# A change to a kernel

A Trainium2 kernel in raw Bass. Each change is traced through the code before it is run; then its result is given, and at the end why.

## The inputs

From the reference program:

~~~python
D_MODEL = 1024
BATCH = 1
SEQ = 512
DEPTH = 2
SSM_WIDTH = D_MODEL // 2
SSM_GROUP = 16
SSM_GROUPS = SSM_WIDTH // SSM_GROUP
SSM_STATE = 64
POOL_WIDTH = D_MODEL // 2
POOL_WINDOWS = (2, 4, 8, 16)
POOL_GROUP = POOL_WIDTH // len(POOL_WINDOWS)
HEAD_DIM = 64
N_HEADS = (D_MODEL // 2) // HEAD_DIM
N_KV_HEADS = 2
GQA_GROUP = N_HEADS // N_KV_HEADS
ATTN_WIDTH = N_HEADS * HEAD_DIM
KV_WIDTH = N_KV_HEADS * HEAD_DIM
BRANCH_WIDTH = D_MODEL // 2
N_BRANCH = 3
CMP_BLOCK = 32
CMP_STRIDE = 16
CMP_HIDDEN = 256
SEL_BLOCK = 64
SEL_TOP = 16
WINDOW = 512
Q_BLOCK = 64
ROPE_THETA = 10000.0
FF_HIDDEN = -(-8 * D_MODEL // (3 * 256)) * 256
DEEPNORM_ALPHA = (2 * DEPTH) ** 0.25
DEEPNORM_BETA = (8 * DEPTH) ** -0.25
LN_EPS = 1e-5
NEG = -1e30
IN_SIZES = (SSM_WIDTH, POOL_WIDTH, ATTN_WIDTH) + (KV_WIDTH,) * 6 + (3 * N_HEADS, N_BRANCH * D_MODEL)
IN_WIDTH = sum(IN_SIZES)
IN_OFFSETS = tuple(sum(IN_SIZES[:i + 1]) for i in range(len(IN_SIZES) - 1))
~~~

The reference program's inputs, by name, type and shape:

~~~text
x: float32 [1, 512, 1024]
positions: int32 [1, 512]
w_in: float32 [2, 1024, 5400]
ssm_a_re: float32 [2, 32, 64]
ssm_a_im: float32 [2, 32, 64]
ssm_log_dt: float32 [2, 32]
ssm_b_re: float32 [2, 32, 64, 16]
ssm_b_im: float32 [2, 32, 64, 16]
ssm_c_re: float32 [2, 32, 16, 64]
ssm_c_im: float32 [2, 32, 16, 64]
ssm_d: float32 [2, 512]
ssm_w_glu: float32 [2, 512, 1024]
pool_w: float32 [2, 4, 128, 128]
pool_scale: float32 [2, 512]
cmp_pos: float32 [2, 2, 32, 64]
cmp_w1: float32 [2, 2, 2048, 256]
cmp_b1: float32 [2, 2, 256]
cmp_w2: float32 [2, 2, 256, 64]
w_branch: float32 [2, 3, 512, 1024]
w_out: float32 [2, 1024, 1024]
ln_g: float32 [2, 2, 1024]
ln_b: float32 [2, 2, 1024]
ffn_w_in: float32 [2, 1024, 5632]
ffn_w_out: float32 [2, 2816, 1024]
~~~

## The kernel

This version passes the check below. Parts that the changes do not touch are left out, as marked.

~~~python
import math
from contextlib import ExitStack
import numpy as np
import concourse.bass as bass
from concourse import mybir
D, S, L, P = 1024, 512, 2, 128
KD = D // P
FF = 2816
KF = FF // P
HD, CH, NCMP, CSTR = 64, 256, 31, 16
SG, SC, SN = 32, 16, 64
TAP, NCH = 8, S // 8
GP = SG // 2
# ... lines 14 to 25 left out
OA2 = OA1 + NA1
OB1 = OA2 + NA2
OB2 = OB1 + 4 * NB1
OGL = OB2 + 4 * NB2
# ... lines 30 to 34 left out
ACT_OUTS = OGL
# ... lines 36 to 52 left out
def build_program(nc, wstream, w1s, smalls, norms, consts, xin, pos, out):
    f32, f32r, i32 = mybir.dt.float32, mybir.dt.float32r, mybir.dt.int32
    ACT = mybir.ActivationFunctionType
    ALU = mybir.AluOpType
# ... lines 57 to 65 stand in the diff
        n = 1
        for d in shape[1:]:
            n *= d
        used[name] = (at, at + n)
        return nc.alloc_sbuf_tensor_at(name, shape, dt, offset=base + 4 * at)
    top = [0]
    def own(name, shape, dt=f32):
        n = 1
        for d in shape[1:]:
            n *= d
        n = -(-n // 8) * 8
        t = place(name, top[0], shape, dt)
        top[0] += n
        return t
# ... lines 80 to 86 left out
    big_at = top[0]
# ... lines 88 to 99 left out
    upool = place("upool", big_at + 20480, [P, 4, S])
# ... lines 101 to 110 left out
    toep = own("toep", [P, 8, P])
# ... lines 112 to 114 left out
    kct = own("kct", [P, NCMP])
    vct = own("vct", [32, 2, HD])
# ... lines 117 to 123 stand in the diff
        nonlocal at
        t = place(name, at, shape)
        at += -(-int(np.prod(shape[1:])) // 8) * 8
        return t
    eph = more("eph", [P, 2, GP, NCH])
    r8m = more("r8m", [P, GP, NCH])
    lam = more("lam", [P, 2, 9, GP])
    php = more("php", [P, 2, 9, GP])
# ... lines 132 to 143 stand in the diff
    gsc = more("gsc", [P, 2, 4, NCH])
    y8 = more("y8", [P, 8, NCH])
    assert at <= big_at + 6144
    yfm = place("yfm", big_at + 6144, [P, 4, S])
    at = xf_at
    vmat = more("vmat", [P, 2, 4, TAP * SC])
    vt = more("vt", [P, 2, 4, P])
    wmat = more("wmat", [P, 2, 4, 9 * SC])
    u8 = more("u8", [P, 8, NCH])
    assert at <= xf_at + 4096
    at = big_at + 8192
    toep_b = more("toep_b", [P, 8, P])
# ... lines 156 to 164 stand in the diff
    zpm = more("zpm", [P, 2, 2, S // 2])
    z2 = more("z2", [P, 2, 2, S // 2])
    zb = more("zb", [P, 2, 16, 2, NCMP])
    assert at <= ys_at + 4096
    hid = place("hid", big_at + 20480, [P, 4, 2 * NCMP])
    hgt = place("hgt", big_at + 20480 + 256, [P, 4, 2 * NCMP])
    hidt = place("hidt", big_at + 20480 + 1536, [P, CH])
    rt1 = place("rt1", big_at + 20480 + 512, [P, S])
    rt2 = place("rt2", big_at + 20480 + 1024, [P, S])
    at = big_at + 12288
    prob = more("prob", [P, 3, 2, S])
# ... lines 176 to 183 left out
    pla = place("pla", xf_at, [P, 4, S])
    plb = place("plb", xf_at + 2048, [P, 4, S])
# ... lines 186 to 199 left out
    with ctx:
        ps = ctx.enter_context(nc.psum_tensor("ps", [P, 8, S], f32))
        def sem(name):
            return ctx.enter_context(nc.semaphore(name))
        raw_loaded = [sem("raw_loaded_even"), sem("raw_loaded_odd")]
        hi_ready, lo_ready, slab_done = sem("hi_ready"), sem("lo_ready"), sem("slab_done")
        act_out_freed, dve_out_freed = sem("act_out_freed"), sem("dve_out_freed")
# ... lines 207 to 211 left out
        toep_zero = sem("toep_zero")
        qgate_psum, qgate_copied, qgate_tok, qgate_tanh = (sem(n) for n in ("qgate_psum", "qgate_copied", "qgate_tok", "qgate_tanh"))
        krot_psum, krot_done = sem("krot_psum"), sem("krot_done")
        vtok_psum, vtok_ready = sem("vtok_psum"), sem("vtok_ready")
        z_perm, z_ready = sem("z_perm"), sem("z_ready")
        z2_in = [sem("z2_keys_in"), sem("z2_values_in")]
        hid_tok, hid_copied, hid_psum, hid_biased, hid_ready = (
            sem(n) for n in ("hid_tok", "hid_copied", "hid_psum", "hid_biased", "hid_ready"))
# ... lines 220 to 228 stand in the diff
        cs_psum, cs_shift, cs_exp, cs_ready, cs_tpsum, cs_tready = (sem(n) for n in ("cs_psum", "cs_shift", "cs_exp", "cs_ready", "cs_tpsum", "cs_tready"))
        s_psum, s_max, s_exp, s_ratio, p_sel, p_win, s_tpsum, pt_sel, pt_win, o_psum, o_hi, o_ready = (
            sem(n) for n in ("s_psum", "s_max", "s_exp", "s_ratio", "p_sel", "p_win", "s_tpsum", "pt_sel", "pt_win", "o_psum", "o_hi", "o_ready"))
        pool_ready, mix_psum, mix_hi, mix_ready = sem("pool_ready"), sem("mix_psum"), sem("mix_hi"), sem("mix_ready")
        glu_tanh, glu_raw, glu_hi, glu_ready = sem("glu_tanh"), sem("glu_raw"), sem("glu_hi"), sem("glu_ready")
        mg_tanh, mg_raw, mg_hi, mg_ready = sem("mg_tanh"), sem("mg_raw"), sem("mg_hi"), sem("mg_ready")
        r_ready, rt_psum, stats_done, var_ready, sd_ready, ln_bc, ln_psum, ln_norm, ln_x = (
            sem(n) for n in ("r_ready", "rt_psum", "stats_done", "var_ready", "sd_ready", "ln_bc", "ln_psum", "ln_norm", "ln_x"))
        ff_tanh, ff_raw, ff_hi, ff_ready = sem("ff_tanh"), sem("ff_raw"), sem("ff_hi"), sem("ff_ready")
# ... lines 238 to 241 left out
        def smv(name, *shape):
            a, b = SM[name]
            v = sm[:, a:b]
            if len(shape) == 2:
                v = v.rearrange("p (a b) -> p a b", a=shape[0])
            return v
# ... lines 248 to 253 stand in the diff
            shape[axis] = n
            return v.to_broadcast(shape)
# ... lines 256 to 269 left out
        def _(pool):
            def wait(signal, value):
                pool.drain()
                pool.wait_ge(signal, value)
                pool.tensor_tensor(carry[:, 0:1], carry[:, 1:2], carry[:, 1:2], ADD)
            pool.dma_start(cn[:, :], consts).then_inc(consts_in, 16)
            pool.dma_start(nrm[:, :, :], norms).then_inc(consts_in, 16)
            pool.dma_start(kro[:, 0, :].bitcast(i32), pos.partition_broadcast(P)).then_inc(consts_in, 16)
# ... lines 278 to 330 stand in the diff
                for i, (blk, k) in enumerate(blocks):
# ... lines 332 to 346 left out
            with pe.Fori(0, L) as l:
                hl_ = l * (NSLAB // 2)
                ao = l * ACT_OUTS
# ... lines 350 to 368 left out
                def a2_slab(i):
                    x_slab(hl_ + (OA2 + i - i % 2) // 2, i % 2, i % 2, act_out_freed, ao + OA2 + (i + 1))
# ... lines 371 to 386 left out
                def s5_mats(b, j):
                    if j:
                        pe.wait_ge(ka_copied, b)
                    pe.wait_ge(mats_ready, b + 1)
                    for q in range(2):
                        for g in range(4):
                            m = pe.transpose(ps[:, 4 + q, P * g:P * g + P], vmat[:, q, g, :], ident)
                    m.then_inc(vt_psum, 1)
                    for g in range(4):
                        for q in range(2):
                            for par in range(2):
                                rows = slice(64 * par, 64 * par + 64)
                                m = pe.matmul(ps[0:SC, 2 + par, P * g:P * g + P], bch[rows, q, g, :], wmats[j % 2][rows, q, g, 0:P],
                                              start=q == 0, stop=q == 1)
# ... lines 401 to 424 stand in the diff
                        for par in range(2):
                            pe.matmul(o(gp, par), tp[:, 2 * gp + par, :], u[:, 2 * gp + par, :], start=gp == 0, stop=False)
                    for gp in range(4):
                        for q in range(2):
                            for par in range(2):
                                rows = slice(64 * par, 64 * par + 64)
                                m = pe.matmul(o(gp, par), wm[rows, q, gp, SC:9 * SC], hst[rows, q, gp, 0:NCH], start=False,
                                              stop=gp == 3 and q == 1)
# ... lines 433 to 448 stand in the diff
                    for m2 in range(2):
                        pe.matmul(ps[64 * h:64 * h + 64, 6, 0:NCMP], w2[:, m2, :], hgt[:, m2, NCMP * h:NCMP * h + NCMP],
                                  start=m2 == 0, stop=m2 == 1)
                for h in range(2):
                    for m2 in range(2):
# ... lines 454 to 462 stand in the diff
                    if j < 3:
# ... lines 464 to 471 left out
                with pe.Fori(0, 4) as j:
# ... lines 473 to 483 left out
                    for kv in range(2):
                        rows = slice(64 * kv, 64 * kv + 64)
# ... lines 486 to 615 left out
        def _(act):
# ... lines 617 to 635 left out
            for g in range(4):
                act.wait_ge(x_in[g], 16)
                act.activation(xh[:, 2 * g:2 * g + 2, :], xf[:, 2 * g:2 * g + 2, :], ACT.Copy).then_inc(x_hi, 1)
# ... lines 639 to 641 left out
            act.activation(sin_t[:, :], sin_t[:, :], ACT.Sin)
# ... lines 643 to 648 stand in the diff
                    slab_out(hl_ + i // 2, i % 2)
                    act.activation(pa[:, i, :], ps[:, i % 2, :], ACT.Copy).then_inc(act_out_freed, 1)
                a1_split(0)
                act.wait_ge(small_in, l * 16 + 16)
                act.activation(st[:, 0, :], smv("ldt"), ACT.Exp).then_inc(dt_ready, 1)
# ... lines 654 to 661 left out
                act.activation(php[:, 0, 1, :], st[:, 3, :], ACT.Sin).then_inc(sincos_ready, 1)
                for i in range(2, NA1):
# ... lines 664 to 671 stand in the diff
                def a2_split(i):
# ... lines 673 to 708 stand in the diff
                    slab_out(hl_ + OB1 // 2, i)
                    if i % 2 == 0:
                        act.activation(upool[:, i // 2, :], ps[:, 0, :], ACT.Copy).then_inc(act_out_freed, 1)
# ... lines 712 to 718 stand in the diff
                    x = act.activation(hid[:, i, :], ps[:, 6 + i // 2, 2 * NCMP * (i % 2):2 * NCMP * (i % 2) + 2 * NCMP], ACT.Identity, bias=b1[:, i:i + 1])
# ... lines 720 to 744 stand in the diff
                    split_hi(h, 1)
                    slab_out(h, 0)
                    act.wait_ge(q_ready, b + 1)
                    act.activation(qraw[:, :], ps[:, 0, :], ACT.Copy, scale=SCALE).then_inc(act_out_freed, 1)
                    def gate(c):
                        slab_out(h, c)
                        act.activation(gates[:, ds(j * 3 + (3 + c), 1), :].rearrange("p a n -> p (a n)"), ps[:, c % 2, :], ACT.Tanh, scale=0.5)\
                           .then_inc(act_out_freed, 1)
# ... lines 753 to 843 left out
        def _(dve):
# ... lines 845 to 849 left out
            def tt(o, a, b, op):
                return dve.tensor_tensor(o, a, b, op)
            def cmul(orr, oi, ar, ai, br, bi, t1, t2, conj=False, neg_i=False):
                tt(t1, ar, br, MUL)
                tt(t2, ai, bi, MUL)
                dve.drain()
                tt(orr, t1, t2, ADD if conj else SUB)
                dve.drain()
                tt(t1, ar, bi, MUL)
                tt(t2, ai, br, MUL)
                dve.drain()
                if neg_i:
                    return dve.scalar_tensor_tensor(oi, t1, -1.0, t2, MUL, SUB)
                return tt(oi, t1, t2, SUB if conj else ADD)
# ... lines 864 to 886 left out
            def gelu(y, t, n):
                tt(t, y, y, MUL)
                dve.drain()
                dve.tensor_scalar(t, t, GELU_A, 1.0, MUL, ADD)
                dve.drain()
                tt(t, t, y, MUL).then_inc(gelu_arg, 1)
                dve.wait_ge(gelu_tanh, n + 1)
                return dve.scalar_tensor_tensor(t, t, 1.0, y, ADD, MUL)
# ... lines 895 to 949 left out
            with dve.Fori(0, L) as l:
                hl_ = l * (NSLAB // 2)
                ao = l * ACT_OUTS
                def a1_lo(i):
                    split_lo(hl_ + i // 2, i % 2 + 1)
# ... lines 955 to 958 left out
                tt(st[:, 2, :], aim, st[:, 0, :], MUL)
                dve.drain()
# ... lines 961 to 981 stand in the diff
                dve.drain()
                tt(st[:, 6, :], st[:, 6, :], st[:, 7, :], ADD)
                dve.drain()
                dve.reciprocal(st[:, 6, :], st[:, 6, :])
# ... lines 986 to 1011 stand in the diff
                dve.wait_ge(rope_done, 1)
                for n, i in enumerate((2, 0, 1)):
# ... lines 1014 to 1019 left out
                    else:
                        v = "p (m e) -> p m e"
                        tt(zpm[:, 0, :, :].rearrange("p e m -> p m e"), rt1[:, :].rearrange(v, e=2), rt2[:, :].rearrange(v, e=2), ADD)\
                            .then_inc(krot_done, 1)
                    dve.drain()
                    if i == 2:
                        dve.memset(tiny[:, 0:1], 0.0).then_inc(z_perm, 1)
                def a2_lo(i):
# ... lines 1028 to 1066 stand in the diff
                def add_skip(b):
                    dve.wait_ge(ka_copied, b + 1)
# ... lines 1069 to 1076 stand in the diff
                        x = tt(zb[:, j, 8 * a:8 * a + 8, :, :], z2[:, j, :, 8 * a:8 * a + 8 * NCMP].rearrange("p h (n t) -> p t h n", t=8),
# ... lines 1078 to 1102 stand in the diff
                    sr, si = (srot[:, q, :, :].rearrange("p g n -> p (g n)") for q in range(2))
                    temps = [x[:, a:a + 256] for x in (ta, tb) for a in (0, 256)]
                    cmul4(sr, si, er, ei, xs[0], xs[1], temps, conj=True, taken=x_state_taken)
                    dve.drain()
                    for q in range(2):
                        dve.tensor_tensor_scan(gsc[:, q, :, :].rearrange("p g n -> p (g n)"), r8m[:, g4, :].rearrange("p g n -> p (g n)"),
                                               srot[:, q, :, :].rearrange("p g n -> p (g n)"), 0.0, MUL, ADD)
                    dve.drain()
                    if j:
                        dve.wait_ge(y_psum, b)
                    v3 = "p (g n) -> p g n"
# ... lines 1114 to 1154 stand in the diff
                    split_lo(h, 1)
                    split_lo(h, 2)
                    dve.wait_ge(q_rot_psum, b + 1)
                    tt(qt1[:, :], qraw[:, :], cos_t[:, :], MUL)
                    tt(qt2[:, :], ps[:, 6, :], sin_t[:, :], MUL)
                    dve.drain()
                    tt(qro[:, :], qt1[:, :], qt2[:, :], ADD).then_inc(q_ready, 1)
                    dve.wait_ge(yfm_in, (l + 1) * 64)
                    gelu(yfm[:, ds(j, 1), :].rearrange("p a n -> p (a n)"), ygt[:, :], l * 5 + j + 1).then_inc(ygelu_ready, 1)
                    split_lo(h, 3)
                    dve.wait_ge(ys_hi, b + 1)
                    o = ysl[:, ds(j, 1), :].rearrange("p a (n t) -> p (a n) t", t=TAP)
                    dve.scalar_tensor_tensor(o, ygt[:, :].rearrange("p (t n) -> p n t", n=NCH), 0.5,
                                             ysh[:, ds(j, 1), :].rearrange("p a (n t) -> p (a n) t", t=TAP).bitcast(f32), MUL, SUB).then_inc(ys_ready, 1)
# ... lines 1169 to 1351 left out
        br = [w_br[l, 0], w_br[l, 1], w_br[l, 2][heads]]
# ... lines 1353 to 1416 left out
    icnt = np.zeros((4, 16), f)
    for g in range(4):
        icnt[g] = 1.0 / np.minimum(np.arange(16) + 1, 2 << g)
# ... lines 1420 to 1437 left out
~~~

## The check

Each version is built for the chip and then run in the instruction-level simulator with its race detector on. The run must end, and the outputs must be finite and agree with the reference within bounds. A version can fail by a data race, a semaphore race, a deadlock, NaN or inf, wrong values, a read of memory that it has not written, or a refusal by the build. The simulator fills memory that was never written with NaN and refuses most reads of bytes that still belong to an earlier tile. The race detector takes semaphore waits and drains, with what follows from them, as order. Queue order serves between TensorE's matmuls and transposes, except in the row-tile case below; on another engine it does not order a compute instruction's write after an earlier compute instruction's read, whatever the distance. It also counts as data races, when nothing orders them, two engines on one PSUM bank and 32-partition quadrant, reads included; two matmuls from different row tiles of one tiling mode into one bank and quadrant; and two Pool instructions in which different Q7 cores both read or both write the same 16 partitions, the cores being counted from each operand's start partition. A wait on an engine's compute instruction covers its earlier compute instructions. Most reads of SBUF or PSUM bytes last written under another tensor's name are refused, padding included.

## Change 1, to the kernel above

~~~diff
--- before.py
+++ after.py
@@ -57,9 +57,9 @@
     AX = mybir.AxisListType
     ds = bass.ds
     ADD, SUB, MUL, MAX, MIN = ALU.add, ALU.subtract, ALU.mult, ALU.max, ALU.min
-    scr_u = nc.dram_tensor("scratch_u", (SC, 8, TAP, NCH), f32).ap()
-    scr_y = nc.dram_tensor("scratch_y", (SC, TAP, 8, NCH), f32).ap()
-    scr_k = nc.dram_tensor("scratch_k", (SC, 8, 2 * P), f32).ap()
+    scr_u = nc.dram_tensor("scratch_u", (4, SC, 8, TAP, NCH), f32).ap()
+    scr_y = nc.dram_tensor("scratch_y", (4, SC, TAP, 8, NCH), f32).ap()
+    scr_k = nc.dram_tensor("scratch_k", (4, SC, 8, 2 * P), f32).ap()
     base = -(-nc.sbuf_base // 32) * 32
     used = {}
     def place(name, at, shape, dt=f32):
@@ -117,7 +117,7 @@
     gq = own("gq", [P, 4, 24])
     tiny = own("tiny", [P, 64])
     carry = own("carry", [1, 8])
-    ubl_b = own("ubl_b", [P, TAP, NCH])
+    ptb = own("ptb", [P, 576])
     pa = place("pa", big_at + 8192, [P, 10, S])
     at = big_at + 8192 + 10 * S
     def more(name, shape):
@@ -132,12 +132,13 @@
     coef = more("coef", [P, 2, GP])
     rp = more("rp", [P, 9, GP])
     st = more("st", [P, 16, GP])
-    ubl = more("ubl", [P, TAP, NCH])
+    u8_c = more("u8_c", [P, 8, NCH])
     hst = more("hst", [P, 2, 4, NCH + 1])
     bch = more("bch", [P, 2, 4, SC])
     ta = more("ta", [P, 576])
     tb = more("tb", [P, 576])
-    gqt = more("gqt", [P, S])
+    gqt = place("gqt", at, [P, S])
+    pta = more("pta", [P, 576])
     assert at <= big_at + 20480, at - big_at
     at = big_at + 4096
     srot = more("srot", [P, 2, 4, NCH])
@@ -156,9 +157,9 @@
     wmat_b = more("wmat_b", [P, 2, 4, 9 * SC])
     u8_b = more("u8_b", [P, 8, NCH])
     assert at <= big_at + 8192 + 6 * S
-    toeps, wmats, u8s = (toep, toep_b), (wmat, wmat_b), (u8, u8_b)
+    u8_d = place("u8_d", big_at + 8192 + 6 * S, [P, 8, NCH])
+    toeps, wmats, u8s = (toep, toep_b), (wmat, wmat_b), (u8, u8_b, u8_c, u8_d)
     ygt = place("ygt", used["toep"][0], [P, S])
-    ubls = (ubl, ubl_b)
     kam = place("kam", ys_at, [SC, 8, P])
     skip = place("skip", ys_at + 1024, [SC, 8, SC])
     at = ys_at
@@ -220,9 +221,11 @@
         kc_psum, kc_ready = sem("kc_psum"), sem("kc_ready")
         gelu_arg, gelu_tanh = sem("gelu_arg"), sem("gelu_tanh")
         dt_ready, angle_ready, sincos_ready = (sem(n) for n in ("dt_ready", "angle_ready", "sincos_ready"))
-        ubl_ready, u_stored, u8_in = sem("ubl_ready"), sem("u_stored"), sem("u8_in")
-        mats_ready, vt_psum, vt_ready, ka_psum, ka_copied, ka_ready, k_stored, toep_in = (
-            sem(n) for n in ("mats_ready", "vt_psum", "vt_ready", "ka_psum", "ka_copied", "ka_ready", "k_stored", "toep_in"))
+        lam_ready, coef_ready, eph_ready = (sem(n) for n in ("lam_ready", "coef_ready", "eph_ready"))
+        u_stored, u8_in = sem("u_stored"), [sem("u8_in_%d" % j) for j in range(4)]
+        mats_ready, vt_psum, vt_ready, ka_psum, ka_copied, ka_ready, k_stored, k_zeroed = (
+            sem(n) for n in ("mats_ready", "vt_psum", "vt_ready", "ka_psum", "ka_copied", "ka_ready", "k_stored", "k_zeroed"))
+        toep_in = [sem("toep_in_even"), sem("toep_in_odd")]
         x_state_psum, x_state_taken, h_ready, y_psum, y8_ready, y_stored, yfm_in = (sem(n) for n in ("x_state_psum", "x_state_taken", "h_ready", "y_psum", "y8_ready", "y_stored", "yfm_in"))
         ygelu_ready, ys_hi, ys_ready = sem("ygelu_ready"), sem("ys_hi"), sem("ys_ready")
         q_rot_psum, q_ready = sem("q_rot_psum"), sem("q_ready")
@@ -248,6 +251,13 @@
         def cnv(name):
             a, b = CN[name]
             return cn[:, a:b]
+        def par_c(name, j):
+            return smv(name, GP, SC)[:, 4 * j:4 * j + 4, :]
+        def over(tab, q, n, j):
+            return tab[:, q, 0:n, 4 * j:4 * j + 4].rearrange("p t g -> p g t").unsqueeze(3).to_broadcast([P, 4, n, SC])
+        def taps(x, n):
+            return x.unsqueeze(2).to_broadcast([P, 4, n, SC])
+        v4 = "p (g t c) -> p g t c"
         def bc(ap, axis, n):
             v = ap.unsqueeze(axis)
             shape = list(v.shape)
@@ -278,53 +288,98 @@
             pool.memset(toep[:, :, :], 0.0).then_inc(toep_zero, 1)
             pool.memset(carry[:, :], 0.0).then_inc(toep_zero, 1)
             pool.wait_ge(toep_zero, 2)
-            pool.dma_start(scr_k[:, :, 0:P], toep[0:SC, :, :]).then_inc(k_stored, 16)
+            for j in range(4):
+                pool.dma_start(scr_k[j, :, :, 0:P], toep[0:SC, :, :]).then_inc(k_zeroed, 16)
+            def tt(o, a, b, op):
+                return pool.tensor_tensor(o, a, b, op)
+            def cmul(orr, oi, ar, ai, br, bi, t1, t2, neg_i=False):
+                tt(t1, ar, br, MUL)
+                tt(t2, ai, bi, MUL)
+                pool.drain()
+                tt(orr, t1, t2, SUB)
+                pool.drain()
+                tt(t1, ar, bi, MUL)
+                tt(t2, ai, br, MUL)
+                pool.drain()
+                if neg_i:
+                    return pool.scalar_tensor_tensor(oi, t1, -1.0, t2, MUL, SUB)
+                return tt(oi, t1, t2, ADD)
             with pool.Fori(0, L) as l:
                 wait(mix_ready, l * 4 + 1)
                 pool.dma_start(sm[:, :], smalls[ds(l, 1), :, :].rearrange("a p n -> p (a n)")).then_inc(small_in, 16)
                 wait(dve_out_freed, l * DVE_OUTS + 4)
                 for j in range(2):
                     pool.dma_start(w1[:, j, :], w1s[ds(l * 2 + j, 1), :, :].rearrange("a p n -> p (a n)")).then_inc(w1_in[j], 16)
-                for n, j in enumerate((1, 0)):
-                    wait(z_perm, l * 2 + (n + 1))
-                    for e in range(2):
-                        for h in range(2):
-                            pool.dma_start(z2[64 * e:64 * e + 64, j, h, :], zpm[64 * h:64 * h + 64, j, e, :]).then_inc(z2_in[j], 16)
-                def store_u(b, j):
-                    wait(ubl_ready, b + 1)
-                    if j == 1:
-                        wait(u8_in, b * 16)
-                    pool.dma_start(scr_u.rearrange("c g t n -> g c (t n)"), ubls[j % 2][:, :, :].rearrange("p t n -> p (t n)")).then_inc(u_stored, 16)
-                def load_u(b, j):
-                    wait(u_stored, b * 16 + 16)
-                    pool.dma_start(u8s[j % 2][:, :, :], scr_u.rearrange("c g t n -> t (c g) n")).then_inc(u8_in, 16)
-                def build_toep(b, j):
-                    wait(ka_ready, b + 1)
-                    if j == 1:
-                        wait(toep_in, b * 16)
-                    pool.dma_start(scr_k[:, :, P:2 * P], kam[:, :, :]).then_inc(k_stored, 16)
-                    wait(k_stored, b * 16 + 32)
-                    rows = scr_k.rearrange("c g x -> (c g) x")
-                    src = bass.AP(tensor=rows.tensor, offset=SC, ap=[[SC, TAP], [2 * P, SC * 8], [1, P]])
-                    pool.dma_start(toeps[j % 2][:, :, :], src).then_inc(toep_in, 16)
-                def move_y(b, j):
-                    wait(y8_ready, b + 2)
+                wait(sincos_ready, l + 1)
+                pool.memset(php[:, 0, 0, :], 1.0)
+                pool.memset(php[:, 1, 0, :], 0.0)
+                pool.memset(eph[:, 0, :, 0:1], 1.0)
+                pool.memset(eph[:, 1, :, 0:1], 0.0)
+                for w in (1, 2, 4):
+                    lo, n = slice(1, w + 1), slice(w + 1, 2 * w + 1)
+                    pr, pi = bc(php[:, 0, w, :], 1, w), bc(php[:, 1, w, :], 1, w)
+                    cmul(php[:, 0, n, :], php[:, 1, n, :], php[:, 0, lo, :], php[:, 1, lo, :], pr, pi, lam[:, 0, lo, :], lam[:, 1, lo, :])
+                    pool.drain()
+                tt(lam[:, 0, :, :], php[:, 0, :, :], rp[:, :, :], MUL)
+                tt(lam[:, 1, :, :], php[:, 1, :, :], rp[:, :, :], MUL).then_inc(lam_ready, 1)
+                pool.tensor_copy(eph[:, :, :, 1], php[:, :, 8, :])
+                pool.drain()
+                w = 1
+                while 2 * w < NCH:
+                    cmul(st[:, 12, :], st[:, 13, :], eph[:, 0, :, w], eph[:, 1, :, w], eph[:, 0, :, w], eph[:, 1, :, w], st[:, 14, :], st[:, 15, :])
+                    pool.drain()
+                    w *= 2
+                    old, new = slice(0, w), slice(w, 2 * w)
+                    cmul(eph[:, 0, :, new], eph[:, 1, :, new], eph[:, 0, :, old], eph[:, 1, :, old],
+                         bc(st[:, 12, :], 2, w), bc(st[:, 13, :], 2, w), r8m[:, :, 0:w], r8m[:, :, w:2 * w])
+                    pool.drain()
+                pool.tensor_copy(r8m[:, :, :], bc(rp[:, 8, :], 2, NCH))
+                pool.drain()
+                pool.memset(r8m[:, :, 0:1], 0.0).then_inc(eph_ready, 1)
+                def mats(b, j):
                     if j:
-                        wait(yfm_in, b * 16)
-                    pool.dma_start(scr_y.rearrange("c t g n -> t c (g n)"), y8[:, :, :].rearrange("p g n -> p (g n)")).then_inc(y_stored, 16)
-                    wait(y_stored, b * 16 + 16)
-                    pool.dma_start(yfm[:, j:j + 1, :].rearrange("p a (t n) -> p (a t) n", n=NCH), scr_y.rearrange("c t g n -> g (c t) n")).then_inc(yfm_in, 16)
-                for j in range(2):
-                    store_u(l * 4 + j, j)
-                    load_u(l * 4 + j, j)
-                for j in range(2):
-                    build_toep(l * 4 + j, j)
+                        wait(ka_psum, b)
+                    t1, t2 = pta[:, 0:64].rearrange("p (g c) -> p g c", g=4), ptb[:, 0:64].rearrange("p (g c) -> p g c", g=4)
+                    cmul(bch[:, 0, :, :], bch[:, 1, :, :], bc(coef[:, 0, 4 * j:4 * j + 4], 2, SC), bc(coef[:, 1, 4 * j:4 * j + 4], 2, SC),
+                         par_c("bre", j), par_c("bim", j), t1, t2)
+                    pool.drain()
+                    t1, t2 = pta[:, 0:512].rearrange(v4, g=4, c=SC), ptb[:, 0:512].rearrange(v4, g=4, c=SC)
+                    cmul(vmat[:, 0, :, :].rearrange("p g (t c) -> p g t c", c=SC), vmat[:, 1, :, :].rearrange("p g (t c) -> p g t c", c=SC),
+                         over(lam, 0, 8, j), over(lam, 1, 8, j), taps(bch[:, 0, :, :], 8), taps(bch[:, 1, :, :], 8), t1, t2)
+                    pool.drain()
+                    if j > 1:
+                        wait(y_psum, b - 1)
+                    wm = wmats[j % 2]
+                    t1, t2 = pta[:, :].rearrange(v4, g=4, c=SC), ptb[:, :].rearrange(v4, g=4, c=SC)
+                    cmul(wm[:, 0, :, :].rearrange("p g (t c) -> p g t c", c=SC), wm[:, 1, :, :].rearrange("p g (t c) -> p g t c", c=SC),
+                         over(lam, 0, 9, j), over(lam, 1, 9, j), taps(par_c("cre", j), 9), taps(par_c("cim", j), 9), t1, t2, neg_i=True).then_inc(mats_ready, 1)
+                wait(coef_ready, l + 1)
+                wait(krot_done, l * 3 + 3)
+                wait(z_perm, l * 2 + 2)
+                wait(vtok_psum, l * 2 + 2)
+                wait(qgate_tok, l + 1)
                 for j in range(4):
-                    move_y(l * 4 + j, j)
-                    if j < 2:
-                        store_u(l * 4 + j + 2, j + 2)
-                        load_u(l * 4 + j + 2, j + 2)
-                        build_toep(l * 4 + j + 2, j + 2)
+                    mats(l * 4 + j, j)
+                wait(y_stored, l * 64 + 64)
+                pool.dma_start(yfm[:, 3:4, :].rearrange("p a (t n) -> p (a t) n", n=NCH), scr_y[3].rearrange("c t g n -> g (c t) n")).then_inc(yfm_in, 16)
+                wait(y_psum, l * 4 + 4)
+                wait(act_out_freed, l * ACT_OUTS + 2 + (OB1 + 7))
+                src = upool
+                for k in range(4):
+                    w, dst = 1 << k, (pla, plb)[k % 2]
+                    tt(dst[:, k:4, w:S], src[:, k:4, w:S], src[:, k:4, 0:S - w], ADD)
+                    pool.tensor_copy(dst[:, k:4, 0:w], src[:, k:4, 0:w])
+                    pool.drain()
+                    src = dst
+                for g in range(4):
+                    w = 2 << g
+                    v = (pla, plb)[g % 2][:, g, :]
+                    ic = cnv("icnt")[:, 16 * g:16 * g + w]
+                    tt(v[:, 0:w], v[:, 0:w], ic, MUL)
+                    pool.scalar_tensor_tensor(v[:, w:S], v[:, w:S], 1.0 / w, upool[:, g, w:S], MUL, SUB)
+                    pool.drain()
+                    x = tt(v[:, 0:w], v[:, 0:w], upool[:, g, 0:w], SUB)
+                x.then_inc(pool_ready, 1)
         @block.tensor
         def _(pe):
             def products(bank, slot, blocks, hi, lo, first=True, last=True):
@@ -401,24 +456,22 @@
                     m.then_inc(ka_psum, 1)
                 def s5_states(b, j):
                     pe.wait_ge(vt_ready, b + 1)
-                    pe.wait_ge(u8_in, b * 16 + 16)
+                    pe.wait_ge(u8_in[j], (l + 1) * 16)
                     if j:
                         pe.wait_ge(x_state_taken, b)
                     for q in range(2):
                         for g in range(8):
                             par, gp = g % 2, g // 2
                             m = pe.matmul(ps[64 * par:64 * par + 64, 1, (4 * q + gp) * NCH:(4 * q + gp + 1) * NCH],
-                                          vt[:, q, gp, 64 * par:64 * par + 64], u8s[j % 2][:, g, :], start=True, stop=True)
+                                          vt[:, q, gp, 64 * par:64 * par + 64], u8s[j][:, g, :], start=True, stop=True)
                     m.then_inc(x_state_psum, 1)
                 def s5_outputs(b, j):
-                    pe.wait_ge(toep_in, b * 16 + 16)
+                    pe.wait_ge(toep_in[j % 2], (l * 2 + (j // 2 + 1)) * 16)
                     pe.wait_ge(h_ready, b + 1)
-                    if j:
-                        pe.wait_ge(y_stored, b * 16)
-                    else:
+                    if j == 0:
                         pe.wait_ge(kc_ready, l + 1)
                     pe.wait_ge(y8_ready, b + 1)
-                    tp, wm, u = toeps[j % 2], wmats[j % 2], u8s[j % 2]
+                    tp, wm, u = toeps[j % 2], wmats[j % 2], u8s[j]
                     def o(gp, par):
                         return ps[:, 6 + par, gp * NCH:(gp + 1) * NCH]
                     for gp in range(4):
@@ -433,16 +486,17 @@
                     m.then_inc(y_psum, 1)
                 def b1_slab(i):
                     x_slab(hl_ + OB1 // 2, i, 5 if i == 7 else 0, act_out_freed, ao + OB1 + i + 2)
+                a2_slab(3)
+                pe.wait_ge(qgate_tanh, l + 1)
                 pe.wait_ge(vtok_ready, l + 1)
-                pe.wait_ge(qgate_tanh, l + 1)
                 pe.wait_ge(hid_copied, l + 1)
-                s5_mats(l * 4, 0)
                 for i in range(2):
                     for j in range(2):
                         rows = slice(64 * j, 64 * j + 2 * NCMP)
                         m = pe.transpose(ps[:, 6 + j, 2 * NCMP * i:2 * NCMP * i + 2 * NCMP], hidt[rows, P * i:P * i + P], ident[rows, rows])
                 m.then_inc(hid_psum, 1)
-                a2_slab(3)
+                s5_mats(l * 4, 0)
+                b1_slab(0)
                 pe.wait_ge(hid_ready, l + 1)
                 w2 = smv("w2", 4, HD)
                 for h in range(2):
@@ -454,9 +508,7 @@
                         m = pe.matmul(ps[0:NCMP, 7, HD * h:HD * h + HD], hgt[:, 2 + m2, NCMP * h:NCMP * h + NCMP], w2[:, 2 + m2, :],
                                       start=m2 == 0, stop=m2 == 1)
                 m.then_inc(kc_psum, 1)
-                pe.wait_ge(act_out_freed, ao + 2 + OA2 + 4)
                 s5_states(l * 4, 0)
-                b1_slab(0)
                 s5_mats(l * 4 + 1, 1)
                 b1_slab(1)
                 for j in range(4):
@@ -643,6 +695,7 @@
             act.activation(cos_t[:, :], cos_t[:, :], ACT.Sin).then_inc(rope_done, 1)
             with act.Fori(0, L) as l:
                 hl_ = l * (NSLAB // 2)
+                ao = l * ACT_OUTS
                 def a1_split(i):
                     split_hi(hl_ + i // 2, i % 2 + 1)
                 def a1_out(i):
@@ -664,8 +717,14 @@
                     a1_out(i)
                     if i < NA1 - 1:
                         a1_split(i + 1)
+                def load_z2(n, j):
+                    act.wait_ge(z_perm, l * 2 + (n + 1))
+                    for e in range(2):
+                        for h in range(2):
+                            act.dma_start(z2[64 * e:64 * e + 64, j, h, :], zpm[64 * h:64 * h + 64, j, e, :]).then_inc(z2_in[j], 16)
                 act.wait_ge(qgate_psum, l + 1)
                 act.activation(gqt[:, :], ps[:, 7, :], ACT.Copy).then_inc(qgate_copied, 1)
+                load_z2(0, 1)
                 act.wait_ge(vtok_psum, l * 2 + 2)
                 act.activation(vtok[:, :, :, :].rearrange("p v t d -> p (v t d)"), ps[:, 2:4, :].rearrange("p b n -> p (b n)"), ACT.Copy)\
                    .then_inc(vtok_ready, 1)
@@ -673,36 +732,64 @@
                     split_hi(hl_ + (OA2 + i - i % 2) // 2, i % 2 + 1)
                 def a2_out(i):
                     slab_out(hl_ + (OA2 + i - i % 2) // 2, i % 2)
-                    act.activation(pa[:, 6 + i, :], ps[:, i % 2, :], ACT.Copy).then_inc(act_out_freed, 1)
+                    for t in range(TAP):
+                        x = act.activation(pa[:, 6 + i, t * NCH:(t + 1) * NCH],
+                                           ps[:, i % 2, :].rearrange("p (n t) -> p t n", t=TAP)[:, TAP - 1 - t, :], ACT.Copy)
+                    x.then_inc(act_out_freed, 1)
+                def store_u(i):
+                    act.wait_ge(act_out_freed, ao + 2 + (OA2 + i + 1))
+                    act.dma_start(scr_u[i].rearrange("c g t n -> g c (t n)"), pa[:, 6 + i, :]).then_inc(u_stored, 16)
+                def load_u(i):
+                    act.wait_ge(u_stored, l * 64 + (16 * i + 16))
+                    act.dma_start(u8s[i][:, :, :], scr_u[i].rearrange("c g t n -> t (c g) n")).then_inc(u8_in[i], 16)
+                def s5_mats(b):
+                    act.wait_ge(vt_psum, b + 1)
+                    act.activation(vt[:, :, :, :].rearrange("p q g n -> p (q g n)"), ps[:, 4:6, :].rearrange("p b n -> p (b n)"), ACT.Copy)\
+                       .then_inc(vt_ready, 1)
+                    act.wait_ge(ka_psum, b + 1)
+                    for par in range(2):
+                        x = act.activation(kam[:, :, :].rearrange("p (g q) n -> p q g n", q=2)[:, par, :, :],
+                                           ps[0:SC, 2 + par, :].rearrange("p (g n) -> p g n", g=4), ACT.Copy)
+                    x.then_inc(ka_copied, 1)
+                def store_k(b, j):
+                    act.wait_ge(ka_ready, b + 1)
+                    act.dma_start(scr_k[j, :, :, P:2 * P], kam[:, :, :]).then_inc(k_stored, 16)
+                def load_toep(b, j):
+                    act.wait_ge(k_stored, b * 16 + 16)
+                    rows = scr_k[j].rearrange("c g x -> (c g) x")
+                    src = bass.AP(tensor=rows.tensor, offset=rows.offset + SC, ap=[[SC, TAP], [2 * P, SC * 8], [1, P]])
+                    act.dma_start(toeps[j % 2][:, :, :], src).then_inc(toep_in[j % 2], 16)
                 a2_split(0)
                 a2_out(0)
+                store_u(0)
+                load_z2(1, 0)
                 a2_split(1)
                 act.wait_ge(qgate_tok, l + 1)
                 act.activation(gq[:, :, :].rearrange("p t c -> p (t c)"), ps[:, 7, 0:96], ACT.Tanh, scale=0.5).then_inc(qgate_tanh, 1)
                 a2_out(1)
+                load_u(0)
+                store_u(1)
                 a2_split(2)
                 a2_out(2)
+                load_u(1)
+                store_u(2)
                 act.wait_ge(hid_tok, l + 1)
                 for j in range(2):
                     rows = slice(64 * j, 64 * j + 2 * NCMP)
                     x = act.activation(hidt[rows, :], ps[rows, 4, 0:CH], ACT.Copy)
                 x.then_inc(hid_copied, 1)
-                def s5_mats(b):
-                    act.wait_ge(vt_psum, b + 1)
-                    act.activation(vt[:, :, :, :].rearrange("p q g n -> p (q g n)"), ps[:, 4:6, :].rearrange("p b n -> p (b n)"), ACT.Copy)\
-                       .then_inc(vt_ready, 1)
-                    act.wait_ge(ka_psum, b + 1)
-                    act.wait_ge(k_stored, b * 16 + 16)
-                    for par in range(2):
-                        x = act.activation(kam[:, :, :].rearrange("p (g q) n -> p q g n", q=2)[:, par, :, :],
-                                           ps[0:SC, 2 + par, :].rearrange("p (g n) -> p g n", g=4), ACT.Copy)
-                    x.then_inc(ka_copied, 1)
                 def s5_outputs(b):
                     act.wait_ge(y_psum, b + 1)
                     for par in range(2):
                         x = act.activation(y8[:, :, :].rearrange("p (g q) n -> p q g n", q=2)[:, par, :, :],
                                            ps[:, 6 + par, 0:4 * NCH].rearrange("p (g n) -> p g n", g=4), ACT.Copy)
                     x.then_inc(y8_ready, 1)
+                def store_y(b, j):
+                    act.wait_ge(y8_ready, b + 2)
+                    act.dma_start(scr_y[j].rearrange("c t g n -> t c (g n)"), y8[:, :, :].rearrange("p g n -> p (g n)")).then_inc(y_stored, 16)
+                def load_y(b, j):
+                    act.wait_ge(y_stored, b * 16 + 16)
+                    act.dma_start(yfm[:, j:j + 1, :].rearrange("p a (t n) -> p (a t) n", n=NCH), scr_y[j].rearrange("c t g n -> g (c t) n")).then_inc(yfm_in, 16)
                 def b1_split(i):
                     split_hi(hl_ + OB1 // 2, i)
                 def b1_out(i):
@@ -712,7 +799,10 @@
                     else:
                         act.activation(gates[:, i // 2, :], ps[:, 5 if i == 7 else 0, :], ACT.Tanh, scale=0.5).then_inc(act_out_freed, 1)
                 a2_split(3)
-                s5_mats(l * 4)
+                a2_out(3)
+                load_u(2)
+                store_u(3)
+                b1_split(1)
                 act.wait_ge(hid_psum, l + 1)
                 b1 = smv("b1")
                 for i in range(4):
@@ -720,25 +810,34 @@
                 x.then_inc(hid_biased, 1)
                 act.wait_ge(gelu_arg, l * 5 + 1)
                 act.activation(hgt[:, :, :], hgt[:, :, :], ACT.Tanh, scale=GELU_B).then_inc(gelu_tanh, 1)
-                a2_out(3)
-                act.wait_ge(kc_psum, l + 1)
-                b1_split(1)
+                s5_mats(l * 4)
+                load_u(3)
+                act.wait_ge(k_zeroed, 64)
+                store_k(l * 4, 0)
                 b1_out(0)
                 b1_split(2)
+                load_toep(l * 4, 0)
                 s5_mats(l * 4 + 1)
+                store_k(l * 4 + 1, 1)
                 b1_out(1)
                 b1_split(3)
+                load_toep(l * 4 + 1, 1)
                 for j in range(4):
-                    s5_outputs(l * 4 + j)
+                    b = l * 4 + j
+                    s5_outputs(b)
+                    store_y(b, j)
                     if j < 3:
                         b1_out(2 * j + 2)
                         b1_split(2 * j + 4)
+                        load_y(b, j)
                     if j < 2:
-                        s5_mats(l * 4 + j + 2)
+                        s5_mats(b + 2)
+                        store_k(b + 2, j + 2)
                     if j < 3:
                         b1_out(2 * j + 3)
                     if j < 2:
                         b1_split(2 * j + 5)
+                        load_toep(b + 2, j + 2)
                 with act.Fori(0, 4) as j:
                     b = l * 4 + j
                     h = hl_ + OB2 // 2 + j * 2
@@ -961,21 +1060,10 @@
                 to_phase(st[:, 2, :], st[:, 3, :], st[:, 4, :]).then_inc(angle_ready, 1)
                 a1_lo(1)
                 a1_lo(2)
-                dve.memset(php[:, 0, 0, :], 1.0)
-                dve.memset(php[:, 1, 0, :], 0.0)
                 dve.memset(hst[:, :, :, 0:1], 0.0)
-                dve.memset(eph[:, 0, :, 0:1], 1.0)
-                dve.memset(eph[:, 1, :, 0:1], 0.0)
-                dve.wait_ge(sincos_ready, l + 1)
-                for w in (1, 2, 4):
-                    lo, n = slice(1, w + 1), slice(w + 1, 2 * w + 1)
-                    pr, pi = bc(php[:, 0, w, :], 1, w), bc(php[:, 1, w, :], 1, w)
-                    cmul(php[:, 0, n, :], php[:, 1, n, :], php[:, 0, lo, :], php[:, 1, lo, :], pr, pi, lam[:, 0, lo, :], lam[:, 1, lo, :])
-                    dve.drain()
-                tt(lam[:, 0, :, :], php[:, 0, :, :], rp[:, :, :], MUL)
-                tt(lam[:, 1, :, :], php[:, 1, :, :], rp[:, :, :], MUL)
-                dve.drain()
                 a1_lo(3)
+                a1_lo(4)
+                dve.wait_ge(lam_ready, l + 1)
                 dve.tensor_scalar(st[:, 5, :], lam[:, 0, 1, :], 1.0, None, SUB)
                 tt(st[:, 6, :], are, are, MUL)
                 tt(st[:, 7, :], aim, aim, MUL)
@@ -986,26 +1074,7 @@
                 cmul(st[:, 8, :], st[:, 9, :], are, aim, st[:, 5, :], lam[:, 1, 1, :], st[:, 10, :], st[:, 11, :], conj=True)
                 dve.drain()
                 tt(coef[:, 0, :], st[:, 8, :], st[:, 6, :], MUL)
-                tt(coef[:, 1, :], st[:, 9, :], st[:, 6, :], MUL)
-                dve.tensor_copy(eph[:, :, :, 1], php[:, :, 8, :])
-                dve.drain()
-                def phasors(w, upto):
-                    while 2 * w < upto:
-                        cmul(st[:, 12, :], st[:, 13, :], eph[:, 0, :, w], eph[:, 1, :, w], eph[:, 0, :, w], eph[:, 1, :, w], st[:, 14, :], st[:, 15, :])
-                        dve.drain()
-                        w *= 2
-                        old, new = slice(0, w), slice(w, 2 * w)
-                        t1 = r8m[:, :, 0:w]
-                        t2 = r8m[:, :, w:2 * w]
-                        cmul(eph[:, 0, :, new], eph[:, 1, :, new], eph[:, 0, :, old], eph[:, 1, :, old],
-                             bc(st[:, 12, :], 2, w), bc(st[:, 13, :], 2, w), t1, t2)
-                        dve.drain()
-                phasors(1, 8)
-                a1_lo(4)
-                phasors(4, NCH)
-                dve.tensor_copy(r8m[:, :, :], bc(rp[:, 8, :], 2, NCH))
-                dve.drain()
-                dve.memset(r8m[:, :, 0:1], 0.0)
+                tt(coef[:, 1, :], st[:, 9, :], st[:, 6, :], MUL).then_inc(coef_ready, 1)
                 dve.wait_ge(act_out_freed, ao + 2 + 4)
                 dve.tensor_copy(zpm[:, 1, :, :].rearrange("p e m -> p m e"), pa[:, 3, :].rearrange("p (m e) -> p m e", e=2)).then_inc(z_perm, 1)
                 a1_lo(5)
@@ -1028,39 +1097,6 @@
                     split_lo(hl_ + (OA2 + i - i % 2) // 2, i % 2 + 1)
                 a2_lo(0)
                 a2_lo(1)
-                def blocks_of(b, j):
-                    if j > 1:
-                        dve.wait_ge(u_stored, b * 16 - 16)
-                    for t in range(TAP):
-                        u = pa[:, j + 6, :].rearrange("p (n t) -> p t n", t=TAP)[:, TAP - 1 - t, :]
-                        x = dve.tensor_copy(ubls[j % 2][:, t, :], u)
-                    x.then_inc(ubl_ready, 1)
-                def par_c(name, j):
-                    return smv(name, GP, SC)[:, 4 * j:4 * j + 4, :]
-                def over(tab, q, n, j):
-                    return tab[:, q, 0:n, 4 * j:4 * j + 4].rearrange("p t g -> p g t").unsqueeze(3).to_broadcast([P, 4, n, SC])
-                def taps(x, n):
-                    return x.unsqueeze(2).to_broadcast([P, 4, n, SC])
-                v4 = "p (g t c) -> p g t c"
-                def input_mats(b, j):
-                    dve.drain()
-                    if j:
-                        dve.wait_ge(ka_psum, b)
-                    t1, t2 = ta[:, 0:64].rearrange("p (g c) -> p g c", g=4), tb[:, 0:64].rearrange("p (g c) -> p g c", g=4)
-                    cmul(bch[:, 0, :, :], bch[:, 1, :, :], bc(coef[:, 0, 4 * j:4 * j + 4], 2, SC), bc(coef[:, 1, 4 * j:4 * j + 4], 2, SC),
-                         par_c("bre", j), par_c("bim", j), t1, t2)
-                    dve.drain()
-                    t1, t2 = ta[:, 0:512].rearrange(v4, g=4, c=SC), tb[:, 0:512].rearrange(v4, g=4, c=SC)
-                    cmul(vmat[:, 0, :, :].rearrange("p g (t c) -> p g t c", c=SC), vmat[:, 1, :, :].rearrange("p g (t c) -> p g t c", c=SC),
-                         over(lam, 0, 8, j), over(lam, 1, 8, j), taps(bch[:, 0, :, :], 8), taps(bch[:, 1, :, :], 8), t1, t2)
-                def output_mats(b, j):
-                    dve.drain()
-                    if j > 1:
-                        dve.wait_ge(y_psum, b - 1)
-                    wmat = wmats[j % 2]
-                    t1, t2 = ta[:, :].rearrange(v4, g=4, c=SC), tb[:, :].rearrange(v4, g=4, c=SC)
-                    cmul(wmat[:, 0, :, :].rearrange("p g (t c) -> p g t c", c=SC), wmat[:, 1, :, :].rearrange("p g (t c) -> p g t c", c=SC),
-                         over(lam, 0, 9, j), over(lam, 1, 9, j), taps(par_c("cre", j), 9), taps(par_c("cim", j), 9), t1, t2, neg_i=True).then_inc(mats_ready, 1)
                 def skips(j):
                     tt(skip[:, :, :], bc(cnv("ident")[0:SC, 0:SC], 1, 8), bc(smv("dsk")[0:SC, 8 * j:8 * j + 8], 2, SC), MUL)
                     dve.drain()
@@ -1069,8 +1105,6 @@
                     tt(kam[:, :, 0:SC], kam[:, :, 0:SC], skip[:, :, :], ADD).then_inc(ka_ready, 1)
                 dve.wait_ge(qgate_tanh, l + 1)
                 dve.tensor_scalar(gq[:, :, :].rearrange("p t c -> p (t c)"), gq[:, :, :].rearrange("p t c -> p (t c)"), 1.0, 0.5, ADD, MUL)
-                dve.wait_ge(act_out_freed, ao + 2 + (OA2 + 1))
-                blocks_of(l * 4, 0)
                 for j in (1, 0):
                     dve.wait_ge(z2_in[j], (l + 1) * 64)
                     for a in range(2):
@@ -1078,25 +1112,14 @@
                                smv("pos")[:, 16 * j + 8 * a:16 * j + 8 * a + 8].unsqueeze(2).unsqueeze(3).to_broadcast([P, 8, 2, NCMP]), ADD)
                     x.then_inc(z_ready, 1)
                 a2_lo(2)
-                input_mats(l * 4, 0)
-                output_mats(l * 4, 0)
-                dve.wait_ge(hid_biased, l + 1)
-                gelu(hid[:, :, :], hgt[:, :, :], l * 5).then_inc(hid_ready, 1)
                 a2_lo(3)
-                dve.wait_ge(act_out_freed, ao + 2 + (OA2 + 2))
-                blocks_of(l * 4 + 1, 1)
-                skips(0)
-                add_skip(l * 4)
-                input_mats(l * 4 + 1, 1)
-                output_mats(l * 4 + 1, 1)
-                dve.wait_ge(kc_psum, l + 1)
-                dve.tensor_scalar(kct[:, :], ps[:, 6, 0:NCMP], 0.5, None, MUL)
-                dve.tensor_scalar(vct[0:NCMP, :, :].rearrange("p h d -> p (h d)"), ps[0:NCMP, 7, 0:2 * HD], 0.5, None, MUL).then_inc(kc_ready, 1)
                 def b1_lo(i):
                     split_lo(hl_ + OB1 // 2, i)
                 def scan(b, j):
                     g4 = slice(4 * j, 4 * j + 4)
                     dve.drain()
+                    if j == 0:
+                        dve.wait_ge(eph_ready, l + 1)
                     dve.wait_ge(x_state_psum, b + 1)
                     xs = [ps[:, 1, 4 * NCH * q:4 * NCH * (q + 1)] for q in range(2)]
                     er, ei = (eph[:, q, g4, :].rearrange("p g n -> p (g n)") for q in range(2))
@@ -1114,41 +1137,25 @@
                     cmul4(hst[:, 0, :, 1:NCH + 1], hst[:, 1, :, 1:NCH + 1], eph[:, 0, g4, :], eph[:, 1, g4, :], gsc[:, 0, :, :], gsc[:, 1, :, :],
                           [x.rearrange(v3, g=4) for x in temps]).then_inc(h_ready, 1)
                 b1_lo(1)
+                dve.wait_ge(hid_biased, l + 1)
+                gelu(hid[:, :, :], hgt[:, :, :], l * 5).then_inc(hid_ready, 1)
+                skips(0)
+                add_skip(l * 4)
+                dve.wait_ge(kc_psum, l + 1)
+                dve.tensor_scalar(kct[:, :], ps[:, 6, 0:NCMP], 0.5, None, MUL)
+                dve.tensor_scalar(vct[0:NCMP, :, :].rearrange("p h d -> p (h d)"), ps[0:NCMP, 7, 0:2 * HD], 0.5, None, MUL).then_inc(kc_ready, 1)
+                b1_lo(2)
                 scan(l * 4, 0)
                 skips(1)
                 add_skip(l * 4 + 1)
-                b1_lo(2)
-                for j in range(2):
-                    input_mats(l * 4 + j + 2, j + 2)
-                    dve.wait_ge(act_out_freed, ao + 2 + (OA2 + 3 + j))
-                    blocks_of(l * 4 + j + 2, j + 2)
-                    output_mats(l * 4 + j + 2, j + 2)
-                    b1_lo(2 * j + 3)
+                b1_lo(3)
+                for j in range(3):
                     scan(l * 4 + j + 1, j + 1)
-                    skips(j + 2)
-                    add_skip(l * 4 + j + 2)
                     b1_lo(2 * j + 4)
-                b1_lo(7)
-                scan(l * 4 + 3, 3)
-                b1_lo(8)
-                dve.wait_ge(y_psum, l * 4 + 4)
-                dve.wait_ge(act_out_freed, ao + 2 + (OB1 + 7))
-                src = upool
-                for k in range(4):
-                    w, dst = 1 << k, (pla, plb)[k % 2]
-                    tt(dst[:, k:4, w:S], src[:, k:4, w:S], src[:, k:4, 0:S - w], ADD)
-                    dve.tensor_copy(dst[:, k:4, 0:w], src[:, k:4, 0:w])
-                    dve.drain()
-                    src = dst
-                for g in range(4):
-                    w = 2 << g
-                    v = (pla, plb)[g % 2][:, g, :]
-                    ic = cnv("icnt")[:, 16 * g:16 * g + w]
-                    tt(v[:, 0:w], v[:, 0:w], ic, MUL)
-                    dve.scalar_tensor_tensor(v[:, w:S], v[:, w:S], 1.0 / w, upool[:, g, w:S], MUL, SUB)
-                    dve.drain()
-                    x = tt(v[:, 0:w], v[:, 0:w], upool[:, g, 0:w], SUB)
-                x.then_inc(pool_ready, 1)
+                    if j < 2:
+                        skips(j + 2)
+                        add_skip(l * 4 + j + 2)
+                        b1_lo(2 * j + 5)
                 with dve.Fori(0, 4) as j:
                     b = l * 4 + j
                     h = hl_ + OB2 // 2 + j * 2
~~~

### Trace

1. The diff in order.
 - Scratch `scr_u/y/k` gain a leading dim of 4. `ubl_b` becomes `ptb`, `ubl` becomes `u8_c`, `pta` shares bytes with `gqt`, and `u8_d` lies on `pa[6]`.
 - Semaphores: new `lam_ready`, `coef_ready`, `eph_ready`, `k_zeroed`; `u8_in` becomes four, `toep_in` two; `ubl_ready` goes.
 - Pool: loses the z2, u, toep and most y DMAs; gains the phasors, `mats`, the last yfm load and the pooling.
 - PE: `a2_slab(3)` moves ahead of the hid transposes, `s5_mats(0)` behind them, and `b1_slab(0)` ahead of the `hid_ready` wait. An `act_out_freed` wait goes.
 - ACT: `a2_out` reorders taps, DMA helpers arrive, `wait_ge(kc_psum)` goes, and the b1 steps move.
 - DVE: loses phasors, matrices, block copies and pooling; its b1/skip/scan order changes.

2. Space: from `at` = 8192 + 5120 = 13312, eph gives 15360, r8m 16384, lam 16672, php 16960, coef 16992, rp 17136, st 17392, u8_c 17904, hst 18424, bch 18552, ta 19128, tb 19704, pta 20280. The limit in the assert is 20480. `ptb` adds 64 floats to the own area, 256 bytes a partition.

3. Does `pta` destroy `gqt` early? Pool does `wait(qgate_tok, l + 1)` before `mats`, and PE signals that after reading `gqt`. Closed by that wait.

4. Tap order: the old code put `pa[:, j+6, 8n + 7-t]` at `ubl[t, n]`. `a2_out` puts bank element `8n + 7-t` at `pa[6+i, 64t + n]`. `store_u` sends the same [128, 512] rows. The values agree.

5. Shared DMA counts: can `u_stored` be met by another store? ACT issues `store_u(0)`, then `load_u(0)` waits 16 before `store_u(1)`; then 32 before `store_u(2)`; 48 before `store_u(3)`; `load_u(3)` waits 64. One store is in flight at a time, and u8_d covers pa[6] only after all four. `k_stored` goes likewise: `load_toep(j)` waits before the next `store_k`. `k_zeroed` is awaited at its full 64. `toep_in[j % 2]` in layer 0 needs 16 for j=0,1 and 32 for j=2,3; `load_toep(2)` follows ACT's wait on y_psum 1, so the even tile is free.

6. Does kam get overwritten while `store_k(0)` reads it, now that `k_stored` is gone from ACT's `s5_mats`? `load_toep(l * 4, 0)` waits 16 on the same engine before `s5_mats(l * 4 + 1)`. Closed. y8 is likewise protected by `load_y`, and after j=3 by Pool's y_stored wait feeding `yfm_in`.

7. Pool phasors: r8m and lam serve as temporaries. Each `cmul` has drains between products and sums, and a drain follows each call. `mats(1)` starts with `wait(ka_psum, 1)`, which drains, so pta, ptb and bch are free. All operands start at partition 0, so a Q7 core meets only its own partitions. None is PSUM, as the Trainium skill's GPSIMD page requires.

8. PE banks: `s5_states(0)` writes bank 1, last used by `a2_slab(3)`. The removed wait was `ao + 2 + OA2 + 4`. `b1_slab(0)` now precedes it with `ao + OB1 + 0 + 2`, and OB1 = OA2 + NA2. With four a2 slabs that is the same number. The hid transposes wait on `qgate_tanh` for bank 7. `s5_mats(0)` comes after `hid_copied` (bank 4) and `vtok_ready` (banks 2 and 3). Closed.

9. The removed ACT line `act.wait_ge(kc_psum, l + 1)` stood before every b1 output. What did it guard? `hgt` is at `big_at + 20480 + 256`, 4·62 = 248 floats, so offsets 256 to 503 from big_at + 20480. `hid` covers 0 to 247. `upool` is at `big_at + 20480`; `upool[:, 0, :]` covers 0 to 511. `b1_out(0)` runs `act.activation(upool[:, i // 2, :], ps[:, 0, :], ACT.Copy)` with i=0, so it overwrites all of hid and hgt.

10. Readers of those bytes: DVE reads hid in `gelu`. PE reads hgt in the w2 matmuls, for example `pe.matmul(ps[64 * h:64 * h + 64, 6, 0:NCMP], w2[:, m2, :], hgt[:, m2, ...])`, eight of them, the last signalling `kc_psum`.

11. Is the ACT write ordered after PE's reads by something else? ACT waits, before `b1_out(0)`: `hid_psum`, `gelu_arg`, then `vt_psum` and `ka_psum` for l*4, `u_stored` 64, `k_zeroed`, `ka_ready` l*4+1, and `slab_out` for b1 slab 0.
 - `vt_psum`/`ka_psum`: PE raises them in `s5_mats(l * 4, 0)`, which stands before the w2 matmuls.
 - `ka_ready`: DVE raises it in `add_skip(l * 4)`, printed before its own `dve.wait_ge(kc_psum, l + 1)`. It covers DVE's gelu, hence hid, but nothing PE does after hid_ready.
 - `slab_out`: it concerns `b1_slab(0)`. The new PE order is `s5_mats`, `b1_slab(0)`, `pe.wait_ge(hid_ready, l + 1)`, w2 matmuls. The slab's completion therefore precedes the hgt reads. Its helper body is left out; no later PE event can be required there without postponing the slab's own signal.
 In the earlier order `b1_slab(0)` came after the w2 matmuls, and ACT also waited on kc_psum. Both orders are gone. The hgt read and the upool[0] write are unordered.

12. Which happens first in a run? PE needs only hid_ready and short matmuls, while ACT needs skips, add_skip and the `store_k` issue after the same gelu. The reads will probably come first in time, so values may be right. The detector counts only waits and drains, and there are none between the two.

13. Progress: `b1_lo(1)` precedes hid_biased on DVE, and ACT does `b1_split(1)` before hid. `b1_lo(2)` meets `b1_split(2)` after `b1_out(0)`; `scan(0)` waits `eph_ready` and x_state_psum, both supplied; `b1_lo(3)` meets `b1_split(3)` after `store_k(1)`, fed by `add_skip(1)` above it. The loop gives 4,5,6,7,8. No cycle appears.

14. Skip over z2: `skips(0)` writes bytes that DVE's zb adds read. gelu's drains lie between. Later calls are preceded by `scan`, which drains. Closed. Pooling on Pool now overlaps DVE's OB2 loop; most placements there are left out, so nothing is concluded.

15. Weighing: the one fault found is `b1_out(0)` writing upool[0] over hgt while PE's w2 matmuls may still read it, on every trip of l, first in layer 0. It rests on printed addresses and order. The forecast is a data race report; wrong values or a refused read would need ACT to overtake PE, which is unlikely.

Verdict before the run: it fails with a data race (chance of passing: 6 in 100).

### Result

The version was refused by the build.

~~~text
ValueError: I-430: Engine Pool is invalid for TensorScalarPtr instruction. Must be DVE. A scalar_tensor_tensor runs only on the Vector engine (DVE), and the compiler refuses the program. Use nc.vector.scalar_tensor_tensor
  line 279, in build_program: @block.gpsimd
  line 362, in _: mats(l * 4 + j, j)
  line 354, in mats: cmul(wm[:, 0, :, :].rearrange("p g (t c) -> p g t c", c=SC), wm[:, 1, :, :].rearrange("p g (t c) -> p g t c", c=SC),
  line 305, in cmul: return pool.scalar_tensor_tensor(oi, t1, -1.0, t2, MUL, SUB)
~~~

## Trying a fix

The message names `scalar_tensor_tensor` on Pool. Change 1 moved `cmul` from DVE to `@block.gpsimd`, and `mats` calls it with `neg_i=True` for `wm[:, 1]`, so its last step is an instruction that only DVE has. The moved pooling makes the same slip in its `1.0 / w` line, which the build had not reached. Pool must keep both jobs, so tensor operations have to supply them. For `neg_i`, a zeroed `oi` gives 0 - t1, then -t1 - t2, with drains between. For pooling, `icnt` at index w - 1 is 1 / min(w, 2 << g) = 1 / w, so that column, broadcast, scales the rest before one subtraction. Behind the refusal stands the race of step 11: `b1_out(0)` over `hgt`. The dropped `kc_psum` wait is itself that fault, so it returns before `b1_out(0)`.

~~~diff
--- before.py
+++ after.py
@@ -303,5 +303,9 @@
                 pool.drain()
                 if neg_i:
-                    return pool.scalar_tensor_tensor(oi, t1, -1.0, t2, MUL, SUB)
+                    pool.memset(oi, 0.0)
+                    pool.drain()
+                    tt(t1, oi, t1, SUB)
+                    pool.drain()
+                    return tt(oi, t1, t2, SUB)
                 return tt(oi, t1, t2, ADD)
             with pool.Fori(0, L) as l:
@@ -377,7 +381,8 @@
                     ic = cnv("icnt")[:, 16 * g:16 * g + w]
                     tt(v[:, 0:w], v[:, 0:w], ic, MUL)
-                    pool.scalar_tensor_tensor(v[:, w:S], v[:, w:S], 1.0 / w, upool[:, g, w:S], MUL, SUB)
+                    z = (pla, plb)[g % 2][:, g:g + 1, w:S]
+                    tt(z, z, bc(ic[:, w - 1:w], 2, S - w), MUL)
                     pool.drain()
-                    x = tt(v[:, 0:w], v[:, 0:w], upool[:, g, 0:w], SUB)
+                    x = tt(v, v, upool[:, g, :], SUB)
                 x.then_inc(pool_ready, 1)
         @block.tensor
@@ -815,4 +820,5 @@
                 act.wait_ge(k_zeroed, 64)
                 store_k(l * 4, 0)
+                act.wait_ge(kc_psum, l + 1)
                 b1_out(0)
                 b1_split(2)
~~~

No `scalar_tensor_tensor` is left on Pool in the printed lines; the replacements are memset and tensor-tensor operations, drained between dependent steps, with no new space or counts. The restored wait closes no cycle: PE reaches `kc_psum` after `hid_ready`, whose ACT inputs come earlier, and `b1_slab(0)` needs no ACT output later than the freed a2 outputs. The main risk is a hidden race between Pool's pooling and DVE's OB2 loop through left-out placements, so the odds are about even. Chance of passing: 57 in 100.

The patched version stopped with an error in the simulator.

~~~text
RuntimeError: Attempt to update semaphore #168 yfm_in in software dma but it must start at 0 and instead its value is 48
~~~

### A second try, on top of the first

The first fault is gone: the version builds, and the run reached a later fault of change 1 that the refusal had hidden. The value 48 on `yfm_in` is three times 16. In `load_y(b, j)` for j = 0, 1, 2, ACT issues the y loads, each adding 16 from a hardware-generated DMA. Pool then issues the `yfm[:, 3:4, :]` load with the same `then_inc(yfm_in, 16)`, a software DMA, and the simulator requires the semaphore to be 0 at that update. Before the change Pool issued all four. One kind of DMA must therefore own the semaphore. ACT already owns three loads, so it takes the fourth: DVE's wait for `(l + 1) * 64` keeps its count, and Pool keeps the pooling. No other printed semaphore mixes ACT's and Pool's DMAs.

~~~diff
--- before.py
+++ after.py
@@ -365,6 +365,4 @@
                 for j in range(4):
                     mats(l * 4 + j, j)
-                wait(y_stored, l * 64 + 64)
-                pool.dma_start(yfm[:, 3:4, :].rearrange("p a (t n) -> p (a t) n", n=NCH), scr_y[3].rearrange("c t g n -> g (c t) n")).then_inc(yfm_in, 16)
                 wait(y_psum, l * 4 + 4)
                 wait(act_out_freed, l * ACT_OUTS + 2 + (OB1 + 7))
@@ -845,4 +843,5 @@
                         b1_split(2 * j + 5)
                         load_toep(b + 2, j + 2)
+                load_y(l * 4 + 3, 3)
                 with act.Fori(0, 4) as j:
                     b = l * 4 + j
~~~

All four loads now come from ACT, so no software DMA updates `yfm_in`, and each layer still adds 64. `load_y(l * 4 + 3, 3)` waits for `y_stored` at l * 64 + 64, which the store just issued supplies, so no cycle arises; the same wait protects `y8` in the next layer. Pool's `y_psum` wait still precedes pooling. A race in the left-out attention placements remains possible, but the run has already passed most of layer 0's moved work. Chance of passing: 66 in 100.

The patched version passed the check.

The pass confirms the patched version, which was not run on a chip; the `kc_psum` wait was not tested alone. Both reported faults are cured. Given up is Pool's last `yfm` load: ACT now waits for `y_stored` itself before its next loop, and for `kc_psum` before `b1_out(0)`. The zero is asked at a semaphore's first software update, since Pool's DMA raises `small_in` again in layer 1. One kind of DMA as owner meets that, but the message does not demand it. Change 1 gave Pool a `cmul` of its own and left DVE's in place. That `b1_slab(0)` needs no ACT output later than the freed a2 outputs rests on the body of `x_slab`, which is left out.

## Why change 1 failed

The engine on which an instruction stands decides whether it may exist at all: by the builder's message, the fused form belongs to the Vector engine. Before the change both lines stood on DVE.

The second run gives another rule: a semaphore that a software DMA raises must start at 0. Before the change Pool issued all four loads, so no hardware DMA had raised the count first.

On a chip. The build refuses this version, so no program exists and nothing reaches a chip.

The trace in hindsight. Step 7 went wrong. It judged Pool's instructions by partitions, drains and PSUM, and never asked whether Pool has each opcode that moved, though both lines that call `pool.scalar_tensor_tensor(` were printed. Step 14 met the pooling move and passed over its instructions too.

Steps 9 to 11 found a different fault, `b1_out(0)` over `hgt`. No run showed it: the build refused the first version, and both tries had the `kc_psum` wait back. Step 15 and the verdict therefore forecast the wrong kind of failure, since the refusal comes before any race check.

Step 5, on the shared DMA counts, left out `yfm_in`, which ACT's `load_y` and Pool's last load both raise. Step 6 met that Pool load but looked only at `y8`. The second run stopped there. Step 1 lists Pool's last `yfm` load as gained, but Pool kept that load while the other three moved to ACT.

To carry over. When a change moves work from the Vector engine to another engine, list each instruction that moves and check that the new engine accepts that opcode, before tracing waits; a fused `scalar_tensor_tensor` runs on the Vector engine alone. When a Pool DMA raises a semaphore, check that nothing, such as a DMA issued from ACT, has raised it before Pool's first update; a semaphore of its own is enough.
